# Encoder block with adaptive normalization, retention, latent attention and gated feed-forward

A Trainium2 kernel in Tile, and a series of changes to it. Each change is traced through the code, then its result is given.

The kernel runs one block over 256 tokens as a Python list of steps that `run` walks, loading up to three weight or modulation tiles ahead through the six `stg` slots. Weights of the projections and the feed-forward, and the activations they multiply, are split into high and low F32R halves, and three matmuls per product accumulate in eight PSUM banks of tag `bank`. Modulation vectors come from `ada_set`, either on the tensor engine in four 32-row partial sums or on the vector engine in an `ada_acc` tile. Large activations share the eight `m8` slots, and pool `mid` gives way to pool `ffn` during the feed-forward's first gate chunk. Semaphores and slots are derived by the framework from the tile accesses in program order.

## The inputs

The reference program's inputs, by name, type and shape:

~~~text
x: float32 [1, 256, 2048]
c: float32 [1, 2048]
positions: int32 [1, 256]
ada_w: float32 [1, 2048, 12288]
ada_b: float32 [1, 12288]
norm1_w: float32 [1, 2048]
w_in: float32 [1, 2048, 5184]
ret_decay: float32 [1, 2, 8]
ret_gn_w: float32 [1, 1024]
ret_gn_b: float32 [1, 1024]
mla_q_norm_w: float32 [1, 512]
w_uq: float32 [1, 512, 1536]
mla_kv_norm_w: float32 [1, 512]
w_ukv: float32 [1, 512, 2048]
mla_out_w: float32 [1, 1024]
w_o: float32 [1, 2048, 2048]
norm2_w: float32 [1, 2048]
w_gate: float32 [1, 2048, 5632]
w_up: float32 [1, 2048, 5632]
w_down: float32 [1, 5632, 2048]
final_norm_w: float32 [2048]
~~~

## The kernel

This version passes the check below.

~~~python
from contextlib import ExitStack
import concourse.bass as bass
import concourse.tile as tile
from concourse import mybir
from concourse.masks import make_identity
from concourse._compat import with_exitstack
F32 = mybir.dt.float32
F32R = mybir.dt.float32r
I32 = mybir.dt.int32
AF = mybir.ActivationFunctionType
ALU = mybir.AluOpType
AX = mybir.AxisListType
P = 128
T = 256
NB = T // P
D = 2048
KT = D // P
DFF = 5632
FT = DFF // P
H = 8
CH = 512
EPS = 1e-6
ROPE_BASE = 10000.0
C_C, C_ADAB, C_N1, C_N2, C_QN, C_KVN, C_OW = 0, 16, 112, 128, 144, 148, 152
N_COLS = 160
R_GA, R_GF, R_GNW, R_GNB, R_FW, R_RD, R_FREQ = 0, 2048, 4096, 5120, 6144, 8192, 8208
N_ROWS = 8304
SH_A, SC_A, GT_A, SH_F, SC_F, GT_F = range(6)
CHUNKS = [("cq", 4096, [512]), ("ck", 4608, [288]), ("ck", 4896, [288])] + [
    (n, 1024 * i + 512 * j, [512]) for j in range(2) for i, n in enumerate("qkvg")
]
WIDE = [("cq", 4096, [512]), ("ck", 4608, [288, 288])] + [(n, 1024 * i, [512, 512]) for i, n in enumerate("qkvg")]
BASE = {"q": 0, "k": 1024, "v": 2048, "g": 3072, "cq": 4096, "ck": 4608}
GROUPS = [(0, 2), (2, 4), (6, 4), (10, 6)]
ADA_PE = "01101101100101"
LEAD = [1, 1, 2, 2, 2, 2, 2]
ADA_PE2 = "011000110101"
ADA_RATE = 0.8
ADA_AHEAD = 4
LOOK = 2
N_FILL = 0
PE_DELAY = 2
DVE_DELAY = 1
@with_exitstack
def encoder_block(ctx: ExitStack, tc: tile.TileContext, x, cols, rows, pos, ada_w, w_in, w_uq, w_ukv, w_o,
                  w_gate, w_up, w_down, out):
    nc = tc.nc
    V, S, G, PE, SY = nc.vector, nc.scalar, nc.gpsimd, nc.tensor, nc.sync
    const = ctx.enter_context(tc.tile_pool(name="const", bufs=1))
    wp = ctx.enter_context(tc.tile_pool(name="wp", bufs=1))
    big = ctx.enter_context(tc.tile_pool(name="big", bufs=8))
    ps = ctx.enter_context(tc.tile_pool(name="ps", bufs=8, space=bass.MemoryType.PSUM))
    def bank():
        return ps.tile([P, 512], F32, name="bank")
    def pairs(b):
        return b.rearrange("p (k t) -> p k t", k=2)
    ident = const.tile([P, P], F32, name="ident")
    make_identity(nc, ident)
    ones = const.tile([P, P], F32, name="ones")
    G.memset(ones, 1.0)
    col = const.tile([P, N_COLS], F32, name="col")
    SY.dma_start(col, cols)
    mod = const.tile([P, 6 * KT], F32, name="mod")
    gain_a = const.tile([P, KT], F32, name="gain_a")
    gain_f = const.tile([P, KT], F32, name="gain_f")
    stat = const.tile([P, 64], F32, name="stat")
    c_act = const.tile([P, KT], F32, name="c_act")
    c_pad = const.tile([P, KT, 32], F32, name="c_pad")
    def rsqrt(o, sums, scale):
        V.tensor_scalar(out=o, in0=sums, scalar1=scale, scalar2=EPS, op0=ALU.mult, op1=ALU.add)
        S.activation(o, o, AF.Sqrt)
        V.reciprocal(o, o)
    def split_weights(src):
        k, n = src.shape
        kt = k // P
        stg = wp.tile([P, kt * n], F32, name="stg", tag="stg", bufs=6)
        SY.dma_start(stg.rearrange("p (k n) -> p k n", k=kt), src.rearrange("(k p) n -> p k n", p=P))
        hi = wp.tile([P, kt * n], F32R, name="whi", tag="whi", bufs=3)
        S.copy(hi, stg)
        lo = wp.tile([P, kt * n], F32R, name="wlo", tag="wlo", bufs=3)
        V.tensor_tensor(lo, stg, hi.bitcast(F32), op=ALU.subtract)
        return hi.rearrange("p (k n) -> p k n", k=kt), lo.rearrange("p (k n) -> p k n", k=kt)
    def mm_tokens(o, a, k, tb, whi, wlo, first, last):
        ah = a[:, k, tb * P:(tb + 1) * P]
        al = a[:, k, T + tb * P:T + (tb + 1) * P]
        PE.matmul(o, lhsT=ah, rhs=whi, start=first, stop=False)
        PE.matmul(o, lhsT=ah, rhs=wlo, start=False, stop=False)
        PE.matmul(o, lhsT=al, rhs=whi, start=False, stop=last)
    def mm_feats(o, a, k, whi, wlo, first, last):
        xh, xl = a[:, k, 0:T], a[:, k, T:2 * T]
        PE.matmul(o, lhsT=whi, rhs=xh, start=first, stop=False)
        PE.matmul(o, lhsT=whi, rhs=xl, start=False, stop=False)
        PE.matmul(o, lhsT=wlo, rhs=xh, start=False, stop=last)
    def split_scaled(dst, k, src, scale, bias, tmp):
        S.activation(tmp, src, AF.Identity, bias=bias, scale=scale)
        S.activation(dst[:, k, 0:T], src, AF.Identity, bias=bias, scale=scale)
        V.tensor_tensor(dst[:, k, T:2 * T], tmp, dst[:, k, 0:T].bitcast(F32), op=ALU.subtract)
    def turn(b, j, tb, src):
        PE.transpose(b[:, j, tb * P:(tb + 1) * P], src, ident)
    def run(steps):
        ahead = [i for i, s in enumerate(steps) if s[0] != "f"]
        tiles, nxt, held = {}, 0, 0
        for i, s in enumerate(steps):
            while nxt < len(ahead) and (ahead[nxt] <= i or len(tiles) + held <= LOOK):
                j = ahead[nxt]
                kind, arg = steps[j][:2]
                tiles[j] = split_weights(arg) if kind == "w" else arg()
                nxt += 1
            if s[0] == "f":
                s[1]()
            elif s[0] == "w":
                held = held + 1 if s[2](*tiles.pop(i)) else 0
            else:
                s[2](tiles.pop(i))
    def f(fn, *args):
        return ("f", lambda: fn(*args))
    late = {}
    def ada_set(pool, sec, k0, nk, rowdst, on_pe):
        n = nk * P
        kk = {1: 8, 2: 4, 3: 2, 4: 2}[nk]
        acc = {}
        def acc_tile():
            return (pool or late["pool"]).tile([P, n], F32, name="ada_acc", tag="ada_acc", bufs=2 if pool else 1, padded_shape=[P, 512])
        def load(t):
            w = wp.tile([P, kk, n], F32, name="stg", tag="stg", bufs=6)
            c0 = sec * D + k0 * P
            SY.dma_start(w, ada_w[t * kk * P:(t + 1) * kk * P, c0:c0 + n].rearrange("(k p) n -> p k n", p=P))
            return w
        def body(t, w):
            if t == 0:
                acc["t"] = bank() if on_pe else acc_tile()
            a = acc["t"]
            for j in range(kk):
                k = t * kk + j
                if on_pe:
                    q = 32 * (k % 4)
                    PE.matmul(a[q:q + 32, 0:n], lhsT=c_pad[:, k], rhs=w[:, j], start=k < 4, stop=k >= KT - 4)
                elif k == 0:
                    V.tensor_scalar(out=a, in0=w[:, j], scalar1=c_act[:, 0:1], scalar2=None, op0=ALU.mult)
                else:
                    V.scalar_tensor_tensor(out=a, in0=w[:, j], scalar=c_act[:, k:k + 1], in1=a, op0=ALU.mult, op1=ALU.add)
        def finish():
            a = acc["t"]
            if on_pe:
                b, a = a, acc_tile()
                S.copy(a, b[:, 0:n])
            acc["a"] = a
            if rowdst is not None:
                r0 = (R_GA if sec == GT_A else R_GF) + k0 * P
                br = wp.tile([1, n], F32, name="bias_row", tag="stg", bufs=6)
                SY.dma_start(br, rows[:, r0:r0 + n])
                V.tensor_tensor(a[0:1, :], a[0:1, :], br, op=ALU.add)
        def spread():
            a = acc["a"]
            b = bank()
            if rowdst is not None:
                PE.matmul(b[:, 0:n], lhsT=ones, rhs=a, start=True, stop=True)
                S.copy(rowdst()[:, k0 * P:k0 * P + n], b[:, 0:n])
                return
            for j in range(nk):
                PE.transpose(b[:, j * P:(j + 1) * P], a[:, j * P:(j + 1) * P], ident)
            ks = slice(sec * KT + k0, sec * KT + k0 + nk)
            m = mod[:, ks]
            parts = b[:, 0:n].rearrange("p (j q) -> p j q", q=P)
            V.tensor_reduce(out=m, in_=parts[:, :, ::32] if on_pe else parts, axis=AX.X, op=ALU.add)
            V.tensor_tensor(m, m, col[:, C_ADAB + ks.start:C_ADAB + ks.stop], op=ALU.add)
            if sec in (SC_A, SC_F):
                g, nw = (gain_a, C_N1) if sec == SC_A else (gain_f, C_N2)
                V.scalar_tensor_tensor(out=g[:, k0:k0 + nk], in0=m, scalar=1.0, in1=col[:, nw + k0:nw + k0 + nk], op0=ALU.add, op1=ALU.mult)
        loads = [("a", lambda t=t: load(t), lambda w, t=t: body(t, w)) for t in range(KT // kk)]
        return loads, [("f", finish), ("f", spread)]
    def ada_stream(pool, sets):
        units, late = [], []
        for st in sets:
            loads, ends = ada_set(pool, *st)
            for u in loads:
                e = [fs for n, fs in late if n == 0]
                late = [(n - 1, fs) for n, fs in late if n > 0]
                units.append([u] + [y for fs in e for y in fs])
            late.append((PE_DELAY if st[-1] else DVE_DELAY, ends))
        if units:
            units.append([y for _, fs in late for y in fs])
        return units
    mid_cm = tc.tile_pool(name="mid", bufs=1)
    mid = mid_cm.__enter__()
    xt = [big.tile([P, D], F32, name="xt", tag="m8") for _ in range(NB)]
    for tb in range(NB):
        SY.dma_start(xt[tb], x[tb * P:(tb + 1) * P, :])
    S.activation(c_act, col[:, C_C:C_C + KT], AF.Silu)
    G.memset(c_pad, 0.0)
    V.tensor_copy(c_pad[:, :, 0:1], c_act.unsqueeze(2))
    xnT = [big.tile([P, KT // 2, T], F32, name="xnT", tag="m8") for _ in range(2)]
    def norm_x():
        for tb in range(NB):
            sq = big.tile([P, D], F32, name="sq", tag="m8")
            S.activation(sq, xt[tb], AF.Square, accum_out=stat[:, tb:tb + 1])
        rsqrt(stat[:, 2:4], stat[:, 0:2], 1.0 / D)
        for tb in range(NB):
            V.tensor_scalar(out=xt[tb], in0=xt[tb], scalar1=stat[:, 2 + tb:3 + tb], scalar2=None, op0=ALU.mult)
    def turn_x(k):
        b = pairs(bank())
        for j in range(2):
            for tb in range(NB):
                turn(b, j, tb, xt[tb][:, (k + j) * P:(k + j + 1) * P])
        S.copy(xnT[k // 8][:, k % 8:k % 8 + 2, :], b)
    post = mid.tile([P, NB], I32, name="post")
    posf = mid.tile([P, NB], F32, name="posf")
    freq = mid.tile([P, 96], F32, name="freq")
    sc_t = mid.tile([P, NB, 2, 96], F32, name="sc_t")
    C1 = 6.28125
    C2 = 1.9350051879882812e-3
    C3 = 3.01991598196748e-7
    TWO_PI = 6.283185307179586
    PI_IN = 3.1415925
    def rotary_tables():
        SY.dma_start(post, pos)
        SY.dma_start(freq, rows[:, R_FREQ:R_FREQ + 96].partition_broadcast(P))
        V.tensor_copy(posf, post)
        for tb in range(NB):
            a = mid.tile([P, 96], F32, name="ang", tag="ang", bufs=2)
            n = mid.tile([P, 96], F32, name="turns", tag="turns", bufs=2)
            V.tensor_scalar(out=a, in0=freq, scalar1=posf[:, tb:tb + 1], scalar2=None, op0=ALU.mult)
            for magic in (1.5 * 2.0 ** 34, 1.5 * 2.0 ** 23):
                V.tensor_scalar(out=n, in0=a, scalar1=1.0 / TWO_PI, scalar2=magic, op0=ALU.mult, op1=ALU.add)
                V.tensor_scalar(out=n, in0=n, scalar1=magic, scalar2=None, op0=ALU.subtract)
                for cc in (C1, C2, C3):
                    V.scalar_tensor_tensor(out=a, in0=n, scalar=-cc, in1=a, op0=ALU.mult, op1=ALU.add)
            V.tensor_scalar(out=sc_t[:, tb, 0], in0=a, scalar1=PI_IN, scalar2=-PI_IN, op0=ALU.min, op1=ALU.max)
            V.tensor_scalar(out=a, in0=a, scalar1=TWO_PI / 4, scalar2=None, op0=ALU.add)
            V.tensor_scalar(out=n, in0=a, scalar1=TWO_PI / 2, scalar2=-TWO_PI, op0=ALU.is_gt, op1=ALU.mult)
            V.tensor_tensor(a, a, n, op=ALU.add)
            V.tensor_scalar(out=sc_t[:, tb, 1], in0=a, scalar1=PI_IN, scalar2=-PI_IN, op0=ALU.min, op1=ALU.max)
        S.activation(sc_t, sc_t, AF.Sin)
    def rope(o, src, tb, heads, half, f0, tmp):
        s = src.rearrange("p (h u d) -> p h u d", h=heads, u=2)
        r = o.rearrange("p (h u d) -> p h u d", h=heads, u=2)
        tm = tmp.rearrange("p (h u d) -> p h u d", h=heads, u=2)
        sin = sc_t[:, tb, 0, f0:f0 + half].unsqueeze(1).broadcast_to([P, heads, half])
        cos = sc_t[:, tb, 1, f0:f0 + half].unsqueeze(1).broadcast_to([P, heads, half])
        V.tensor_tensor(tm[:, :, 0], s[:, :, 1], sin, op=ALU.mult)
        V.tensor_tensor(tm[:, :, 1], s[:, :, 0], sin, op=ALU.mult)
        for u in range(2):
            V.tensor_tensor(r[:, :, u], s[:, :, u], cos, op=ALU.mult)
        V.tensor_tensor(r[:, :, 0], r[:, :, 0], tm[:, :, 0], op=ALU.subtract)
        V.tensor_tensor(r[:, :, 1], r[:, :, 1], tm[:, :, 1], op=ALU.add)
    gate_a = mid.tile([P, D], F32, name="gate_a")
    pacc = {n: mid.tile([P, NB, 1024], F32, name=f"acc_{n}") for n in "qkvg"}
    pacc["cq"] = mid.tile([P, NB, 512], F32, name="acc_cq")
    pacc["ck"] = mid.tile([P, NB, 576], F32, name="acc_ck")
    h1 = {}
    def project(gi, name, c0, widths):
        k0, nk = GROUPS[gi]
        st = {}
        def body(kp, whi, wlo):
            kw = min(2, nk - kp)
            if kp == 0:
                st["o"] = [[bank() for _ in range(NB)] for _ in widths]
            o = st["o"]
            for j in range(kw):
                for i, n in enumerate(widths):
                    ns = slice(sum(widths[:i]), sum(widths[:i]) + n)
                    for tb in range(NB):
                        mm_tokens(o[i][tb][:, 0:n], h1[gi][(kp + j) // 4], (kp + j) % 4, tb, whi[:, j, ns], wlo[:, j, ns], kp + j == 0, kp + j == nk - 1)
            if kp + kw < nk:
                return
            d0 = c0 - BASE[name]
            for i, n in enumerate(widths):
                for tb in range(NB):
                    d = pacc[name][:, tb, d0:d0 + n]
                    if gi == 0:
                        S.copy(d, o[i][tb][:, 0:n])
                    else:
                        V.tensor_tensor(d, d, o[i][tb][:, 0:n], op=ALU.add)
                d0 += n
        return [
            ("w", w_in[(k0 + kp) * P:(k0 + min(kp + 2, nk)) * P, c0:c0 + sum(widths)], lambda hi, lo, kp=kp: body(kp, hi, lo))
            for kp in range(0, nk, 2)
        ]
    def build_h1(gi):
        k0, nk = GROUPS[gi]
        h1[gi] = []
        for j in range(nk):
            k = k0 + j
            if j % 4 == 0:
                h1[gi].append(big.tile([P, 4, 2 * T], F32R, name="actt", tag="m8"))
            tmp = mid.tile([P, T], F32, name="hfull", tag="hfull", bufs=2)
            split_scaled(h1[gi][j // 4], j % 4, xnT[k // 8][:, k % 8, :], gain_a[:, k:k + 1], mod[:, SH_A * KT + k:SH_A * KT + k + 1], tmp)
    steps = [f(norm_x)]
    for u in ada_stream(mid, [(SC_A, *GROUPS[0], None, True), (SH_A, *GROUPS[0], None, True)]):
        steps += u
    steps += [f(turn_x, 0), f(build_h1, 0)]
    for gi, (k0, nk) in enumerate(GROUPS[:-1]):
        g0, gn_ = GROUPS[gi + 1]
        units = ada_stream(mid, [
            (sec, k, min(4, g0 + gn_ - k), None, ADA_PE[2 * gi + i] == "1") for k in range(g0, g0 + gn_, 4) for i, sec in enumerate((SC_A, SH_A))
        ])
        chunks = WIDE if nk == 1 else CHUNKS
        ws = [w for c in chunks for w in project(gi, *c)]
        lead = len(ws) - LEAD[gi]
        used = 0
        for i, w in enumerate(ws):
            steps.append(w)
            want = len(units) if i + 1 >= lead else len(units) * (i + 1) // lead
            for u in units[used:want]:
                steps += u
            used = max(used, want)
            if i == min(lead, len(ws) - 1):
                steps.append(f(build_h1, gi + 1))
            if gi == 0 and 2 * (i + 1) < KT:
                steps.append(f(turn_x, 2 * (i + 1)))
            if gi == 0 and i == len(ws) - 1:
                steps += [f(turn_x, k) for k in range(2 * len(ws) + 2, KT, 2)]
        if gi == 2:
            steps.append(f(rotary_tables))
    last = len(GROUPS) - 1
    lat = {}
    def lat_stats(name, s0):
        a = pacc[name]
        for tb in range(NB):
            sq = mid.tile([P, 512], F32, name="sq5", tag="sq5", bufs=2)
            S.activation(sq, a[:, tb, 0:512], AF.Square, accum_out=stat[:, s0 + tb:s0 + tb + 1])
        rsqrt(stat[:, s0 + 2:s0 + 4], stat[:, s0:s0 + 2], 1.0 / 512)
        for tb in range(NB):
            V.tensor_scalar(out=a[:, tb, 0:512], in0=a[:, tb, 0:512], scalar1=stat[:, s0 + 2 + tb:s0 + 3 + tb], scalar2=None, op0=ALU.mult)
    def lat_turn(name, cw):
        a = pacc[name]
        lat[name] = big.tile([P, 4, 2 * T], F32R, name=f"lat_{name}", tag="m8")
        for g in range(2):
            b = pairs(bank())
            for j in range(2):
                for tb in range(NB):
                    turn(b, j, tb, a[:, tb, (2 * g + j) * P:(2 * g + j + 1) * P])
            for j in range(2):
                k = 2 * g + j
                tmp = mid.tile([P, T], F32, name="hfull", tag="hfull", bufs=2)
                split_scaled(lat[name], k, b[:, j], col[:, cw + k:cw + k + 1], 0.0, tmp)
    krd = mid.tile([P, NB, 2, 64], F32, name="krd")
    krT = mid.tile([P, T], F32, name="krT")
    def kr_rope():
        for tb in range(NB):
            tmp = mid.tile([P, 512], F32, name="rtmp", tag="sq5", bufs=2)
            rope(krd[:, tb, 0], pacc["ck"][:, tb, 512:576], tb, 1, 32, 64, tmp[:, 0:64])
            V.tensor_copy(krd[:, tb, 1], krd[:, tb, 0])
    def kr_turn():
        b = pairs(bank())
        for tb in range(NB):
            turn(b, 0, tb, krd[:, tb].rearrange("p a d -> p (a d)"))
        S.copy(krT, b[:, 0])
    m = {}
    def mla_tiles():
        for n in ("qnT", "knT"):
            m[n] = big.tile([P, H, T], F32, name=n, tag="m8")
        m["v"] = big.tile([P, NB, 1024], F32, name="vm", tag="m8")
        m["att"] = big.tile([P, NB, 1024], F32, name="att", tag="m8")
    qrT = mid.tile([P, 4, T], F32, name="qrT")
    def up_q(hf):
        st = {}
        def body(k, whi, wlo):
            if k == 0:
                st["n"] = [pairs(bank()) for _ in range(2)]
                st["r"] = [bank() for _ in range(NB)]
            wh = whi.rearrange("p k (h d) -> p (k h) d", d=192)
            wl = wlo.rearrange("p k (h d) -> p (k h) d", d=192)
            for h in range(4):
                mm_feats(st["n"][h // 2][:, h % 2], lat["cq"], k, wh[:, h, 0:P], wl[:, h, 0:P], k == 0 and h % 2 == 0, k == 3 and h % 2 == 1)
            for tb in range(NB):
                mm_tokens(st["r"][tb][:, 0:T], lat["cq"], k, tb, wh[:, :, P:192], wl[:, :, P:192], k == 0, k == 3)
        def roll():
            st["qr"] = []
            for tb in range(NB):
                qs = mid.tile([P, T], F32, name="qs", tag="hfull", bufs=2)
                S.copy(qs, st["r"][tb][:, 0:T])
                qr = mid.tile([P, 512], F32, name="qr", tag="sq5", bufs=2)
                rope(qr[:, 0:T], qs, tb, 4, 32, 64, qr[:, T:2 * T])
                st["qr"].append(qr)
            for i in range(2):
                S.copy(m["qnT"][:, hf * 4 + 2 * i:hf * 4 + 2 * i + 2], st["n"][i])
        def turned():
            tr = pairs(bank())
            for tb in range(NB):
                for g in range(2):
                    turn(tr, g, tb, st["qr"][tb][:, g * P:(g + 1) * P])
            S.copy(qrT[:, hf * 2:hf * 2 + 2], tr)
        ws = [("w", w_uq[k * P:(k + 1) * P, hf * 768:(hf + 1) * 768], lambda hi, lo, k=k: body(k, hi, lo)) for k in range(4)]
        return ws + [f(roll)], [f(turned)]
    def up_kv(hf):
        st = {}
        def body(k, whi, wlo):
            if k == 0:
                st["n"] = [pairs(bank()) for _ in range(2)]
                st["v"] = [bank() for _ in range(NB)]
            wh = whi.rearrange("p k (h d) -> p (k h) d", d=256)
            wl = wlo.rearrange("p k (h d) -> p (k h) d", d=256)
            for h in range(4):
                mm_feats(st["n"][h // 2][:, h % 2], lat["ck"], k, wh[:, h, 0:P], wl[:, h, 0:P], k == 0 and h % 2 == 0, k == 3 and h % 2 == 1)
            for tb in range(NB):
                mm_tokens(st["v"][tb], lat["ck"], k, tb, wh[:, :, P:256], wl[:, :, P:256], k == 0, k == 3)
            if k == 3:
                for i in range(2):
                    S.copy(m["knT"][:, hf * 4 + 2 * i:hf * 4 + 2 * i + 2], st["n"][i])
                for tb in range(NB):
                    S.copy(m["v"][:, tb, hf * 512:(hf + 1) * 512], st["v"][tb])
        return [("w", w_ukv[k * P:(k + 1) * P, hf * 1024:(hf + 1) * 1024], lambda hi, lo, k=k: body(k, hi, lo)) for k in range(4)]
    scale_m = 192.0 ** -0.5
    mla = {}
    def mla_scores(h):
        p0 = (h % 2) * 64
        sc = pairs(bank())
        for tb in range(NB):
            ts = slice(tb * P, (tb + 1) * P)
            PE.matmul(sc[:, tb], lhsT=m["qnT"][:, h, ts], rhs=m["knT"][:, h, :], start=True, stop=False)
            PE.matmul(sc[:, tb], lhsT=qrT[p0:p0 + 64, h // 2, ts], rhs=krT[p0:p0 + 64, :], start=False, stop=True)
        st = mid.tile([P, 8], F32, name="st", tag="st", bufs=4)
        V.tensor_reduce(out=st[:, 0:2], in_=sc, axis=AX.X, op=ALU.max)
        V.tensor_scalar(out=st[:, 2:4], in0=st[:, 0:2], scalar1=-scale_m, scalar2=None, op0=ALU.mult)
        p = mid.tile([P, NB, T], F32, name="prob", tag="prob", bufs=2)
        for tb in range(NB):
            S.activation(p[:, tb], sc[:, tb], AF.Exp, bias=st[:, 2 + tb:3 + tb], scale=scale_m, accum_out=st[:, 4 + tb:5 + tb])
        V.reciprocal(st[:, 6:8], st[:, 4:6])
        mla[h] = [st, p]
    def mla_turn(h):
        tr = pairs(bank())
        for tb in range(NB):
            for sb in range(NB):
                turn(tr, sb, tb, mla[h][1][:, tb, sb * P:(sb + 1) * P])
        pT = mid.tile([P, NB, T], F32, name="probT", tag="probT", bufs=2)
        S.copy(pT, tr)
        mla[h].append(pT)
    def mla_out(h):
        st, _, pT = mla.pop(h)
        o = bank()[:, 0:T].rearrange("p (b e) -> p b e", b=NB)
        for tb in range(NB):
            for sb in range(NB):
                PE.matmul(o[:, tb], lhsT=pT[:, sb, tb * P:(tb + 1) * P], rhs=m["v"][:, sb, h * P:(h + 1) * P], start=sb == 0, stop=sb == 1)
        for tb in range(NB):
            S.activation(m["att"][:, tb, h * P:(h + 1) * P], o[:, tb], AF.Copy, scale=st[:, 6 + tb:7 + tb])
    def mla_step(i):
        if i < H:
            mla_scores(i)
        if 1 <= i <= H:
            mla_turn(i - 1)
        if 2 <= i:
            mla_out(i - 2)
    mixed = {}
    def mla_stats():
        att = m["att"]
        for tb in range(NB):
            for hf in range(2):
                sq = mid.tile([P, 512], F32, name="sq5", tag="sq5", bufs=2)
                S.activation(sq, att[:, tb, hf * 512:(hf + 1) * 512], AF.Square, accum_out=stat[:, 12 + 2 * tb + hf:13 + 2 * tb + hf])
        V.tensor_reduce(out=stat[:, 16:18], in_=stat[:, 12:16].rearrange("p (b h) -> p b h", b=NB), axis=AX.X, op=ALU.add)
        rsqrt(stat[:, 18:20], stat[:, 16:18], 1.0 / 1024)
        for tb in range(NB):
            V.tensor_scalar(out=att[:, tb], in0=att[:, tb], scalar1=stat[:, 18 + tb:19 + tb], scalar2=None, op0=ALU.mult)
    def mla_pack(hf):
        mixed[2 + hf] = big.tile([P, 4, 2 * T], F32R, name="actt", tag="m8")
        for h in range(4 * hf, 4 * hf + 4, 2):
            b = pairs(bank())
            for j in range(2):
                for tb in range(NB):
                    turn(b, j, tb, m["att"][:, tb, (h + j) * P:(h + j + 1) * P])
            for j in range(2):
                tmp = mid.tile([P, T], F32, name="hfull", tag="hfull", bufs=2)
                split_scaled(mixed[2 + hf], (h + j) % 4, b[:, j], col[:, C_OW + h + j:C_OW + h + j + 1], 0.0, tmp)
    dist = mid.tile([P, 384], F32, name="dist")
    lg = mid.tile([P, 16], F32, name="lg")
    gnst = mid.tile([P, NB, H, 2], F32, name="gnst")
    scale_r = 128.0 ** -0.5
    qkT, roped, ret = {}, {}, {}
    y, gn = pacc["q"], pacc["k"]
    def ret_tables():
        ii = mid.tile([P, 384], I32, name="ii", tag="rout", bufs=2)
        G.iota(ii, pattern=[[1, 384]], base=-P, channel_multiplier=-1)
        V.tensor_copy(dist, ii)
        SY.dma_start(lg, rows[:, R_RD:R_RD + 16].partition_broadcast(P))
        S.activation(lg, lg, AF.Exp)
        V.tensor_scalar(out=lg[:, 0:8], in0=lg[:, 0:8], scalar1=-1.0, scalar2=None, op0=ALU.mult)
    def ret_rope(name, hf):
        roped[name] = []
        for tb in range(NB):
            tmp = mid.tile([P, 512], F32, name="rtmp", tag="sq5", bufs=2)
            r = mid.tile([P, 512], F32, name="rout", tag="rout", bufs=2)
            rope(r, pacc[name][:, tb, hf * 512:(hf + 1) * 512], tb, 4, 64, 0, tmp)
            roped[name].append(r)
    def ret_turn(name, hf):
        if hf == 0:
            qkT[name] = big.tile([P, H, T], F32, name=name + "T", tag="m8")
        for g in range(2):
            b = pairs(bank())
            for j in range(2):
                for tb in range(NB):
                    turn(b, j, tb, roped[name][tb][:, (2 * g + j) * P:(2 * g + j + 1) * P])
            S.copy(qkT[name][:, hf * 4 + 2 * g:hf * 4 + 2 * g + 2], b)
    def ret_scores(h):
        dec = mid.tile([P, 384], F32, name="dec", tag="dec", bufs=2)
        V.tensor_scalar(out=dec, in0=dist, scalar1=lg[:, h:h + 1], scalar2=None, op0=ALU.mult)
        V.scalar_tensor_tensor(out=dec, in0=dist, scalar=lg[:, 8 + h:9 + h], in1=dec, op0=ALU.mult, op1=ALU.min)
        S.activation(dec, dec, AF.Exp)
        sc = pairs(bank())
        for sb in range(NB):
            PE.matmul(sc[:, sb], lhsT=qkT["k"][:, h, sb * P:(sb + 1) * P], rhs=qkT["q"][:, h, :], start=True, stop=True)
        pT = mid.tile([P, NB, T], F32, name="rP", tag="prob", bufs=2)
        for sb in range(NB):
            V.scalar_tensor_tensor(out=pT[:, sb], in0=sc[:, sb], scalar=scale_r, in1=dec[:, P - sb * P:P - sb * P + T], op0=ALU.mult, op1=ALU.mult)
        ret[h] = pT
    def ret_out(h):
        pT = ret.pop(h)
        o = bank()[:, 0:T].rearrange("p (b e) -> p b e", b=NB)
        for tb in range(NB):
            for sb in range(NB):
                PE.matmul(o[:, tb], lhsT=pT[:, sb, tb * P:(tb + 1) * P], rhs=pacc["v"][:, sb, h * P:(h + 1) * P], start=sb == 0, stop=sb == 1)
        for tb in range(NB):
            bs = mid.tile([P, 6], F32, name="bs", tag="bs", bufs=4)
            V.bn_stats(out=bs, in_=o[:, tb])
            V.bn_aggr(out=gnst[:, tb, h], in_=bs)
        S.copy(y[:, :, h * P:(h + 1) * P], o)
    def gn_rows():
        SY.dma_start(gn, rows[:, R_GNW:R_GNW + 2048].rearrange("a (u n) -> a u n", u=2).partition_broadcast(P))
    def swish():
        for tb in range(NB):
            a = pacc["g"][:, tb]
            S.activation(a, a, AF.Silu)
    def ret_norm(hf):
        hs = slice(4 * hf, 4 * hf + 4)
        fs = slice(hf * 512, (hf + 1) * 512)
        mean, var = gnst[:, :, hs, 0], gnst[:, :, hs, 1]
        rsqrt(var, var, 1.0)
        V.scalar_tensor_tensor(out=mean, in0=mean, scalar=-1.0, in1=var, op0=ALU.mult, op1=ALU.mult)
        for tb in range(NB):
            for h in range(4 * hf, 4 * hf + 4):
                yy = y[:, tb, h * P:(h + 1) * P]
                S.activation(yy, yy, AF.Identity, bias=gnst[:, tb, h, 0:1], scale=gnst[:, tb, h, 1:2])
            V.tensor_tensor(y[:, tb, fs], y[:, tb, fs], gn[:, 0, fs], op=ALU.mult)
            V.tensor_tensor(y[:, tb, fs], y[:, tb, fs], gn[:, 1, fs], op=ALU.add)
            V.tensor_tensor(y[:, tb, fs], y[:, tb, fs], pacc["g"][:, tb, fs], op=ALU.mult)
    def ret_pack(hf):
        mixed[hf] = big.tile([P, 4, 2 * T], F32R, name="actt", tag="m8")
        for g in range(2):
            b = pairs(bank())
            for j in range(2):
                h = 4 * hf + 2 * g + j
                for tb in range(NB):
                    turn(b, j, tb, y[:, tb, h * P:(h + 1) * P])
            hs = slice(2 * g, 2 * g + 2)
            S.copy(mixed[hf][:, hs, 0:T], b)
            V.tensor_tensor(mixed[hf][:, hs, T:2 * T], b, mixed[hf][:, hs, 0:T].bitcast(F32), op=ALU.subtract)
    x2 = {}
    x2T = [pacc[n].rearrange("p b (k t) -> p (b k) t", t=T) for n in "vg"]
    def out_proj(k0):
        def chunk(n):
            st = {}
            cs = slice(n * CH, (n + 1) * CH)
            def evac(tb, o):
                if k0:
                    if n == 0:
                        x2[tb] = big.tile([P, D], F32, name=f"x2_{tb}", tag="m8")
                    S.copy(x2[tb][:, cs], o)
                    return
                xc = pacc["cq"][:, tb]
                SY.dma_start(xc, x[tb * P:(tb + 1) * P, cs])
                d = x2[tb][:, cs]
                V.tensor_tensor(d, d, o, op=ALU.add)
                V.tensor_tensor(d, d, gate_a[:, cs], op=ALU.mult)
                V.tensor_tensor(d, d, xc, op=ALU.add)
                sq = mid.tile([P, 512], F32, name="sq5", tag="sq5", bufs=2)
                S.activation(sq, d, AF.Square, accum_out=stat[:, 20 + 4 * tb + n:21 + 4 * tb + n])
            def body(k, whi, wlo):
                if k == k0:
                    st["o"] = [bank() for _ in range(NB)]
                    st["w"] = []
                st["w"].append((k, whi, wlo))
                if n == 3 and not k0 and k in (2, 4):
                    return True
                for tb in range(NB):
                    for q, hi, lo in st["w"]:
                        for j in range(2):
                            mm_tokens(st["o"][tb], mixed[q // 4], q % 4 + j, tb, hi[:, j], lo[:, j], q + j == k0, q + j == k0 + 7)
                    if k == k0 + 6:
                        evac(tb, st["o"][tb])
                st["w"] = []
            return [("w", w_o[k * P:(k + 2) * P, cs], lambda hi, lo, k=k: body(k, hi, lo)) for k in range(k0, k0 + 8, 2)]
        return [chunk(n) for n in range(4)]
    def turn_x2(n):
        for g in range(2):
            k = 4 * n + 2 * g
            b = pairs(bank())
            for j in range(2):
                for tb in range(NB):
                    turn(b, j, tb, x2[tb][:, (k + j) * P:(k + j + 1) * P])
            S.copy(x2T[k // 8][:, k % 8:k % 8 + 2], b)
    rstd_b = mid.tile([P, T], F32, name="rstd_b")
    def norm_x2():
        V.tensor_reduce(out=stat[:, 28:30], in_=stat[:, 20:28].rearrange("p (b n) -> p b n", b=NB), axis=AX.X, op=ALU.add)
        rsqrt(stat[:, 30:32], stat[:, 28:30], 1.0 / D)
        b = bank()
        for tb in range(NB):
            dg = mid.tile([P, P], F32, name="dg", tag="dg", bufs=2)
            V.tensor_scalar(out=dg, in0=ident, scalar1=stat[:, 30 + tb:31 + tb], scalar2=None, op0=ALU.mult)
            PE.matmul(b[:, tb * P:(tb + 1) * P], lhsT=ones, rhs=dg, start=True, stop=True)
        S.copy(rstd_b, b[:, 0:T])
    h2 = {}
    def build_h2(k):
        if k % 4 == 0:
            h2[k // 4] = big.tile([P, 4, 2 * T], F32R, name="actt", tag="m8")
        v = x2T[k // 8][:, k % 8:k % 8 + 2]
        V.tensor_tensor(v, v, rstd_b.unsqueeze(1).broadcast_to([P, 2, T]), op=ALU.mult)
        for j in range(2):
            tmp = mid.tile([P, T], F32, name="hfull", tag="hfull", bufs=2)
            split_scaled(h2[k // 4], k % 4 + j, v[:, j], gain_f[:, k + j:k + j + 1], mod[:, SH_F * KT + k + j:SH_F * KT + k + j + 1], tmp)
    plan = []
    first = [project(last, *c) for c in CHUNKS]
    filler = [w for c in first[3:] for w in c]
    def fill(n):
        for _ in range(min(n, len(filler))):
            plan.append(filler.pop(0))
    for c in first[:3]:
        plan += c
    plan += [f(lat_stats, "cq", 4), f(lat_stats, "ck", 8), f(kr_rope)]
    fill(3)
    plan += [f(mla_tiles), f(lat_turn, "cq", C_QN), f(lat_turn, "ck", C_KVN), f(kr_turn)]
    fill(2)
    q0, q0t = up_q(0)
    q1, q1t = up_q(1)
    plan += q0 + up_kv(0) + q0t
    for i in range(4):
        plan.append(f(mla_step, i))
        fill(1)
    plan += [f(ret_tables), f(ret_rope, "q", 0)] + q1 + [f(ret_turn, "q", 0), f(ret_rope, "k", 0)] + up_kv(1) + q1t + [f(ret_turn, "k", 0)]
    for i in range(4, H + 2):
        plan.append(f(mla_step, i))
        fill(1)
    plan.append(f(ret_rope, "q", 1))
    fill(len(filler))
    plan.append(f(swish))
    plan += [f(mla_stats), f(ret_scores, 0), f(ret_turn, "q", 1), f(ret_rope, "k", 1), f(ret_scores, 1), f(ret_out, 0), f(mla_pack, 0)]
    plan += [f(ret_turn, "k", 1), f(gn_rows), f(mla_pack, 1)]
    filler += [w for c in out_proj(8) for w in c]
    for h in range(2, H):
        plan.append(f(ret_scores, h))
        fill(1)
        plan.append(f(ret_out, h - 1))
        fill(1)
        if h == 5:
            plan.append(f(ret_norm, 0))
    plan += [f(ret_out, H - 1), f(ret_pack, 0), f(ret_norm, 1)]
    fill(len(filler))
    plan.append(f(ret_pack, 1))
    for n, c in enumerate(out_proj(0)):
        plan += c[:2]
        if n:
            plan.append(f(turn_x2, n - 1))
        plan += c[2:]
    units = ada_stream(mid, [
        (sec, 4 * i, 4, (lambda: gate_a) if sec == GT_A else None, ADA_PE2[4 * j + i] == "1")
        for j, sec in enumerate((GT_A, SC_F, SH_F)) for i in range(4)
    ])
    pe = dma = 0.0
    for s in plan:
        steps.append(s)
        if s[0] == "w":
            pe += 2.6
            dma += 1.5
        else:
            pe += 1.0
        for _ in range(2):
            if units and dma < pe * ADA_RATE + ADA_AHEAD:
                steps += units.pop(0)
                pe += 0.5
                dma += 1.5
    for u in units:
        steps += u
    def gate_f_tile():
        late["gate_f"] = big.tile([P, D], F32, name="gate_f", tag="m8")
    fill_f = ada_stream(mid, [(GT_F, 4 * i, 4, lambda: late["gate_f"], True) for i in range(N_FILL)])
    steps += [f(gate_f_tile)]
    for u in fill_f[:6]:
        steps += u
    steps += [f(turn_x2, 3), f(norm_x2)]
    for u in fill_f[6:]:
        steps += u
    def ffn_tiles():
        mid_cm.__exit__(None, None, None)
        late["pool"] = ctx.enter_context(tc.tile_pool(name="ffn", bufs=1))
        late["ap"] = late["pool"].tile([P, FT, 2 * T], F32R, name="ap")
    def sg_tile():
        late["sg"] = big.tile([P, 2, NB, CH], F32, name="sgs", tag="m8")
    def pack(j):
        for g in range(2):
            b = pairs(bank())
            ap = late["ap"]
            for i in range(2):
                for tb in range(NB):
                    turn(b, i, tb, late["sg"][:, j % 2, tb, (2 * g + i) * P:(2 * g + i + 1) * P])
            ks = slice(4 * j + 2 * g, 4 * j + 2 * g + 2)
            S.copy(ap[:, ks, 0:T], b)
            V.tensor_tensor(ap[:, ks, T:2 * T], b, ap[:, ks, 0:T].bitcast(F32), op=ALU.subtract)
    def gate_up(j, name, w):
        st = {}
        def body(kp, whi, wlo):
            if kp == 0:
                st["o"] = [bank() for _ in range(NB)]
            o = st["o"]
            for i in range(2):
                k = kp + i
                for tb in range(NB):
                    mm_tokens(o[tb], h2[k // 4], k % 4, tb, whi[:, i], wlo[:, i], k == 0, k == KT - 1)
            if kp < KT - 2:
                return
            for tb in range(NB):
                sg = late["sg"][:, j % 2, tb]
                if name == "g":
                    S.activation(sg, o[tb], AF.Silu)
                else:
                    V.tensor_tensor(sg, o[tb], sg, op=ALU.mult)
        cs = slice(j * CH, (j + 1) * CH)
        return [("w", w[kp * P:(kp + 2) * P, cs], lambda hi, lo, kp=kp: body(kp, hi, lo)) for kp in range(0, KT, 2)]
    units = ada_stream(None, [(GT_F, 4 * i, 4, lambda: late["gate_f"], False) for i in range(N_FILL, 4)])
    n_ch = DFF // CH
    for j in range(n_ch):
        ws = gate_up(j, "g", w_gate) + gate_up(j, "u", w_up)
        if j == 0:
            steps.append(f(build_h2, 0))
        for i, w in enumerate(ws):
            if j == 0 and i < 7:
                steps.append(f(build_h2, 2 * i + 2))
            if j == 0 and i == 7:
                steps += [f(ffn_tiles), f(sg_tile)]
            steps.append(w)
            if i == 2 and j:
                steps.append(f(pack, j - 1))
            if i % 5 == 4 and j and units:
                steps += units.pop(0)
    for u in units:
        steps += u
    def fw_tile():
        late["fw"] = big.tile([P, D], F32, name="fw", tag="m8")
        SY.dma_start(late["fw"], rows[:, R_FW:R_FW + D].partition_broadcast(P))
    def down(n):
        st = {}
        cs = slice(n * CH, (n + 1) * CH)
        def evac(tb):
            tmp = late["sg"][:, n % 2, tb]
            d = x2[tb][:, cs]
            V.tensor_tensor(tmp, st["o"][tb], late["gate_f"][:, cs], op=ALU.mult)
            V.tensor_tensor(d, d, tmp, op=ALU.add)
            S.activation(tmp, d, AF.Square, accum_out=stat[:, 32 + 4 * tb + n:33 + 4 * tb + n])
            V.tensor_tensor(d, d, late["fw"][:, cs], op=ALU.mult)
        def body(kp, whi, wlo):
            if kp == 0:
                st["o"] = [bank() for _ in range(NB)]
                st["w"] = []
            st["w"].append((kp, whi, wlo))
            if n == 3 and FT - 6 <= kp < FT - 2:
                return True
            for tb in range(NB):
                for q, hi, lo in st["w"]:
                    for i in range(2):
                        mm_tokens(st["o"][tb], late["ap"], q + i, tb, hi[:, i], lo[:, i], q + i == 0, q + i == FT - 1)
                if kp == FT - 2:
                    evac(tb)
                    if n == 3:
                        finish(tb)
            st["w"] = []
        return [("w", w_down[kp * P:(kp + 2) * P, cs], lambda hi, lo, kp=kp: body(kp, hi, lo)) for kp in range(0, FT, 2)]
    def finish(tb):
        s = stat[:, 40 + tb:41 + tb]
        V.tensor_reduce(out=s, in_=stat[:, 32 + 4 * tb:36 + 4 * tb], axis=AX.X, op=ALU.add)
        rsqrt(s, s, 1.0 / D)
        for n in range(4):
            cs = slice(n * CH, (n + 1) * CH)
            if n % 2:
                V.tensor_scalar(out=x2[tb][:, cs], in0=x2[tb][:, cs], scalar1=s, scalar2=None, op0=ALU.mult)
            else:
                S.activation(x2[tb][:, cs], x2[tb][:, cs], AF.Copy, scale=s)
            SY.dma_start(out[tb * P:(tb + 1) * P, cs], x2[tb][:, cs])
    for n in range(4):
        ws = down(n)
        if n == 0:
            steps += ws[:2] + [f(pack, n_ch - 1)] + ws[2:4] + [f(fw_tile)] + ws[4:]
        else:
            steps += ws
    run(steps)
def kernel(**inputs):
    import numpy as np
    import concourse.bacc as bacc
    from concourse.bass_utils import run_bass_kernel_spmd
    a = {k: np.asarray(v) for k, v in inputs.items()}
    def as_cols(v):
        return v.reshape(-1, P).T
    freqs = np.array(
        [ROPE_BASE ** (-2.0 * i / 128) for i in range(64)] + [ROPE_BASE ** (-2.0 * i / 64) for i in range(32)], np.float32
    )
    ab = a["ada_b"][0]
    cols = np.concatenate([as_cols(v) for v in (
        a["c"][0], ab, a["norm1_w"][0], a["norm2_w"][0], a["mla_q_norm_w"][0], a["mla_kv_norm_w"][0], a["mla_out_w"][0],
    )], axis=1)
    rows = np.concatenate([
        ab[GT_A * D:(GT_A + 1) * D], ab[GT_F * D:(GT_F + 1) * D], a["ret_gn_w"][0], a["ret_gn_b"][0], a["final_norm_w"],
        a["ret_decay"][0].reshape(-1), freqs,
    ])[None, :]
    arrays = {
        "x": a["x"][0], "cols": cols, "rows": rows, "pos": a["positions"][0].reshape(NB, P).T,
        "ada_w": a["ada_w"][0], "w_in": a["w_in"][0], "w_uq": a["w_uq"][0], "w_ukv": a["w_ukv"][0], "w_o": a["w_o"][0],
        "w_gate": a["w_gate"][0], "w_up": a["w_up"][0], "w_down": a["w_down"][0],
    }
    arrays = {k: np.ascontiguousarray(v) for k, v in arrays.items()}
    nc = bacc.Bacc("TRN2", target_bir_lowering=False, num_devices=1)
    aps = [nc.dram_tensor(f"in_{k}", v.shape, mybir.dt.from_np(v.dtype), kind="ExternalInput").ap() for k, v in arrays.items()]
    o = nc.dram_tensor("out", (T, D), F32, kind="ExternalOutput").ap()
    with tile.TileContext(nc) as tc:
        encoder_block(tc, *aps, o)
    r = run_bass_kernel_spmd(nc, [{f"in_{k}": v for k, v in arrays.items()}], core_ids=[0])
    return r.results[0]["out"][None]
~~~

## The check

Each version is built for the chip and then run in the instruction-level simulator with its race detector on. The run must end, and the outputs must be finite and agree with the reference within bounds. A version can fail by a data race (a PSUM bank conflict among them), a semaphore race, a deadlock, NaN or inf, wrong values, a read of memory that it has not written, or a refusal by the build. The simulator fills memory that was never written with NaN and refuses most reads of bytes that still belong to an earlier tile. Tile gives a tile its slot at its first write; tiles of one tag take their slots in the order in which the code first writes them, while other ready work may be reordered; a deadlock over slots is found when the kernel is built.

## Change 1, to the kernel above

This one passes the check and is taken as given; some later changes start from it.

~~~diff
--- before.py
+++ after.py
@@ -31,16 +31,16 @@
 ]
 WIDE = [("cq", 4096, [512]), ("ck", 4608, [288, 288])] + [(n, 1024 * i, [512, 512]) for i, n in enumerate("qkvg")]
 BASE = {"q": 0, "k": 1024, "v": 2048, "g": 3072, "cq": 4096, "ck": 4608}
-GROUPS = [(0, 2), (2, 4), (6, 4), (10, 6)]
-ADA_PE = "01101101100101"
-LEAD = [1, 1, 2, 2, 2, 2, 2]
-ADA_PE2 = "011000110101"
-ADA_RATE = 0.8
-ADA_AHEAD = 4
+GROUPS = [(0, 1), (1, 1), (2, 2), (4, 4), (8, 4), (12, 4)]
+ADA_PE = "1111111111"
+LEAD = [1, 1, 3, 3, 3]
+ADA_PE2 = "110110110110"
+ADA_RATE = 0.85
+ADA_AHEAD = 4.0
 LOOK = 2
-N_FILL = 0
-PE_DELAY = 2
-DVE_DELAY = 1
+N_FILL = 1
+PE_DELAY = 1
+DVE_DELAY = 3
 @with_exitstack
 def encoder_block(ctx: ExitStack, tc: tile.TileContext, x, cols, rows, pos, ada_w, w_in, w_uq, w_ukv, w_o,
                   w_gate, w_up, w_down, out):
@@ -161,8 +161,7 @@
                 PE.transpose(b[:, j * P:(j + 1) * P], a[:, j * P:(j + 1) * P], ident)
             ks = slice(sec * KT + k0, sec * KT + k0 + nk)
             m = mod[:, ks]
-            parts = b[:, 0:n].rearrange("p (j q) -> p j q", q=P)
-            V.tensor_reduce(out=m, in_=parts[:, :, ::32] if on_pe else parts, axis=AX.X, op=ALU.add)
+            V.tensor_reduce(out=m, in_=b[:, 0:n].rearrange("p (j q) -> p j q", q=P), axis=AX.X, op=ALU.add)
             V.tensor_tensor(m, m, col[:, C_ADAB + ks.start:C_ADAB + ks.stop], op=ALU.add)
             if sec in (SC_A, SC_F):
                 g, nw = (gain_a, C_N1) if sec == SC_A else (gain_f, C_N2)
@@ -523,13 +522,12 @@
     def ret_norm(hf):
         hs = slice(4 * hf, 4 * hf + 4)
         fs = slice(hf * 512, (hf + 1) * 512)
-        mean, var = gnst[:, :, hs, 0], gnst[:, :, hs, 1]
+        var = gnst[:, :, hs, 1]
         rsqrt(var, var, 1.0)
-        V.scalar_tensor_tensor(out=mean, in0=mean, scalar=-1.0, in1=var, op0=ALU.mult, op1=ALU.mult)
         for tb in range(NB):
             for h in range(4 * hf, 4 * hf + 4):
                 yy = y[:, tb, h * P:(h + 1) * P]
-                S.activation(yy, yy, AF.Identity, bias=gnst[:, tb, h, 0:1], scale=gnst[:, tb, h, 1:2])
+                V.tensor_scalar(out=yy, in0=yy, scalar1=gnst[:, tb, h, 0:1], scalar2=gnst[:, tb, h, 1:2], op0=ALU.subtract, op1=ALU.mult)
             V.tensor_tensor(y[:, tb, fs], y[:, tb, fs], gn[:, 0, fs], op=ALU.mult)
             V.tensor_tensor(y[:, tb, fs], y[:, tb, fs], gn[:, 1, fs], op=ALU.add)
             V.tensor_tensor(y[:, tb, fs], y[:, tb, fs], pacc["g"][:, tb, fs], op=ALU.mult)
~~~

## Change 2, on top of change 1

~~~diff
--- before.py
+++ after.py
@@ -92,8 +92,11 @@
         PE.matmul(o, lhsT=whi, rhs=xl, start=False, stop=False)
         PE.matmul(o, lhsT=wlo, rhs=xh, start=False, stop=last)
     def split_scaled(dst, k, src, scale, bias, tmp):
-        S.activation(tmp, src, AF.Identity, bias=bias, scale=scale)
         S.activation(dst[:, k, 0:T], src, AF.Identity, bias=bias, scale=scale)
+        if isinstance(bias, float):
+            V.tensor_scalar(out=tmp, in0=src, scalar1=scale, scalar2=None, op0=ALU.mult)
+        else:
+            V.tensor_scalar(out=tmp, in0=src, scalar1=scale, scalar2=bias, op0=ALU.mult, op1=ALU.add)
         V.tensor_tensor(dst[:, k, T:2 * T], tmp, dst[:, k, 0:T].bitcast(F32), op=ALU.subtract)
     def turn(b, j, tb, src):
         PE.transpose(b[:, j, tb * P:(tb + 1) * P], src, ident)
~~~

The change computes `tmp` in `split_scaled` with `V.tensor_scalar` instead of a second `S.activation`, with a branch on whether `bias` is a float. Two things are to be checked: whether every caller's `bias` reaches the branch that applies it, and whether `tmp` agrees with the activation's value closely enough that `dst`'s high and low halves still sum to the scaled input.

`build_h1` and `build_h2` pass a column slice of `mod` as `bias`; `lat_turn` and `mla_pack` pass the literal `0.0`. `isinstance(bias, float)` is true only for the literal, where multiplying by `scale` alone loses nothing. The slices take the `else` branch, `op0=ALU.mult` with `scale` and `op1=ALU.add` with `bias`. Both are `[P, 1]` F32 columns, which meets the rule of the Trainium skill (VectorE: DVE Perf Modes) that two such scalars share a dtype. Every caller's bias is applied.

The activation writes the high half into `dst[:, k, 0:T]`, rounded to F32R. `tmp` is the F32 value from the vector engine, which rounds after the multiply and again after the add, so it can differ from the activation's fused value in the last bits. The last instruction subtracts the stored high half from `tmp`, so that difference lands in the low half. High plus low gives `tmp` back up to the F32R rounding of the low half, and `tmp` is the scaled and shifted source to F32 rounding.

Verdict: it passes the check.

Result: the version passed the check.

## Change 3, to the kernel above

~~~diff
--- before.py
+++ after.py
@@ -38,6 +38,9 @@
 ADA_RATE = 0.8
 ADA_AHEAD = 4
 LOOK = 2
+FILL_A = [3, 2]
+FILL_M = [1, 1, 1, 1, 1, 1, 1, 1, 1, 1]
+FILL_R = [1, 1, 1, 1, 1, 1, 1, 1, 1, 1, 1, 1]
 N_FILL = 0
 PE_DELAY = 2
 DVE_DELAY = 1
@@ -616,19 +619,19 @@
     for c in first[:3]:
         plan += c
     plan += [f(lat_stats, "cq", 4), f(lat_stats, "ck", 8), f(kr_rope)]
-    fill(3)
+    fill(FILL_A[0])
     plan += [f(mla_tiles), f(lat_turn, "cq", C_QN), f(lat_turn, "ck", C_KVN), f(kr_turn)]
-    fill(2)
+    fill(FILL_A[1])
     q0, q0t = up_q(0)
     q1, q1t = up_q(1)
     plan += q0 + up_kv(0) + q0t
     for i in range(4):
         plan.append(f(mla_step, i))
-        fill(1)
+        fill(FILL_M[i])
     plan += [f(ret_tables), f(ret_rope, "q", 0)] + q1 + [f(ret_turn, "q", 0), f(ret_rope, "k", 0)] + up_kv(1) + q1t + [f(ret_turn, "k", 0)]
     for i in range(4, H + 2):
         plan.append(f(mla_step, i))
-        fill(1)
+        fill(FILL_M[i])
     plan.append(f(ret_rope, "q", 1))
     fill(len(filler))
     plan.append(f(swish))
@@ -637,9 +640,9 @@
     filler += [w for c in out_proj(8) for w in c]
     for h in range(2, H):
         plan.append(f(ret_scores, h))
-        fill(1)
+        fill(FILL_R[2 * h - 4])
         plan.append(f(ret_out, h - 1))
-        fill(1)
+        fill(FILL_R[2 * h - 3])
         if h == 5:
             plan.append(f(ret_norm, 0))
     plan += [f(ret_out, H - 1), f(ret_pack, 0), f(ret_norm, 1)]
@@ -768,11 +771,16 @@
         rsqrt(s, s, 1.0 / D)
         for n in range(4):
             cs = slice(n * CH, (n + 1) * CH)
-            if n % 2:
-                V.tensor_scalar(out=x2[tb][:, cs], in0=x2[tb][:, cs], scalar1=s, scalar2=None, op0=ALU.mult)
+            d = x2[tb][:, cs]
+            if n == 3:
+                V.scalar_tensor_tensor(out=d, in0=d, scalar=s, in1=late["fw"][:, cs], op0=ALU.mult, op1=ALU.mult)
+            elif n == 2 and tb == 0:
+                V.tensor_scalar(out=d, in0=d, scalar1=s, scalar2=None, op0=ALU.mult)
+            elif n == 1 and tb == 1:
+                V.tensor_scalar(out=d, in0=d, scalar1=s, scalar2=None, op0=ALU.mult)
             else:
-                S.activation(x2[tb][:, cs], x2[tb][:, cs], AF.Copy, scale=s)
-            SY.dma_start(out[tb * P:(tb + 1) * P, cs], x2[tb][:, cs])
+                S.activation(d, d, AF.Copy, scale=s)
+            SY.dma_start(out[tb * P:(tb + 1) * P, cs], d)
     for n in range(4):
         ws = down(n)
         if n == 0:
~~~

The change replaces fixed `fill` counts with lists, and in `finish` redistributes the final scaling between engines, with `late["fw"]` as a factor for `n == 3`. Two things are to be checked: whether the `FILL_A`, `FILL_M` and `FILL_R` indices stay in range and give the intended counts, and whether each chunk of `x2[tb]` is multiplied by `late["fw"]` exactly once across `evac` and `finish`.

`FILL_A` has 2 entries, read at 0 and 1. `FILL_M` has 10, read at `i` = 0 to 3 and 4 to 9. `FILL_R` has 12, and `2 * h - 4` and `2 * h - 3` for `h` = 2 to 7 run from 0 to 11. The counts are 3 and 2, then all ones, so 15 projection steps are placed by these calls and the remaining 9 of 24 by `fill(len(filler))`. This place holds.

In `down`, the last `body` call of each `n` runs `evac(tb)`, and for `n == 3` then `finish(tb)`. The last line of `evac`, `V.tensor_tensor(d, d, late["fw"][:, cs], op=ALU.mult)`, has no condition, so all four chunks of `x2[tb]` already carry the weight when `finish` starts.

`finish` scales chunks 0, 1 and 2 by `s` only. For chunk 3 its `V.scalar_tensor_tensor` multiplies by `s` and by `late["fw"][:, cs]` again. Columns 1536 to 2047 of both token blocks hold x·s·fw·fw, which differs from x·s·fw wherever the final norm weight is not one.

Verdict: it gives wrong values.

Result: the version gave wrong values.

~~~text
output 0 (1, 256, 2048): relative error 9.703e-01 (under 2e-2 is asked for); farthest at (0, 161, 1910): 81.77760314941406 for 27.198755264282227
~~~

## Change 4, on top of change 1

~~~diff
--- before.py
+++ after.py
@@ -161,7 +161,8 @@
                 PE.transpose(b[:, j * P:(j + 1) * P], a[:, j * P:(j + 1) * P], ident)
             ks = slice(sec * KT + k0, sec * KT + k0 + nk)
             m = mod[:, ks]
-            V.tensor_reduce(out=m, in_=b[:, 0:n].rearrange("p (j q) -> p j q", q=P), axis=AX.X, op=ALU.add)
+            parts = b[:, 0:n].rearrange("p (j q) -> p j q", q=P)
+            V.tensor_reduce(out=m, in_=parts[:, :, ::32] if on_pe else parts, axis=AX.X, op=ALU.add)
             V.tensor_tensor(m, m, col[:, C_ADAB + ks.start:C_ADAB + ks.stop], op=ALU.add)
             if sec in (SC_A, SC_F):
                 g, nw = (gain_a, C_N1) if sec == SC_A else (gain_f, C_N2)
@@ -522,12 +523,13 @@
     def ret_norm(hf):
         hs = slice(4 * hf, 4 * hf + 4)
         fs = slice(hf * 512, (hf + 1) * 512)
-        var = gnst[:, :, hs, 1]
+        mean, var = gnst[:, :, hs, 0], gnst[:, :, hs, 1]
         rsqrt(var, var, 1.0)
+        V.scalar_tensor_tensor(out=mean, in0=mean, scalar=-1.0, in1=var, op0=ALU.mult, op1=ALU.mult)
         for tb in range(NB):
             for h in range(4 * hf, 4 * hf + 4):
                 yy = y[:, tb, h * P:(h + 1) * P]
-                V.tensor_scalar(out=yy, in0=yy, scalar1=gnst[:, tb, h, 0:1], scalar2=gnst[:, tb, h, 1:2], op0=ALU.subtract, op1=ALU.mult)
+                S.activation(yy, yy, AF.Identity, bias=gnst[:, tb, h, 0:1], scale=gnst[:, tb, h, 1:2])
             V.tensor_tensor(y[:, tb, fs], y[:, tb, fs], gn[:, 0, fs], op=ALU.mult)
             V.tensor_tensor(y[:, tb, fs], y[:, tb, fs], gn[:, 1, fs], op=ALU.add)
             V.tensor_tensor(y[:, tb, fs], y[:, tb, fs], pacc["g"][:, tb, fs], op=ALU.mult)
~~~

The change reduces only every 32nd transposed column when `on_pe` is set, and normalizes retention heads with an `AF.Identity` activation whose bias is the rewritten `mean`. Two things are to be checked: whether the strided `parts` view covers every column that holds a partial sum, and whether `mean` and `var` in `gnst` hold the bias and scale that the activation needs when it reads them.

An `on_pe` set multiplies by `c_pad[:, k]`, whose columns 1 to 31 are zero, into rows from `q = 32 * (k % 4)`. Its partial sums stand in rows 0, 32, 64 and 96 of `a`. After the transpose they are columns 0, 32, 64 and 96 of each 128-wide block, and `parts[:, :, ::32]` takes those four. A vector set has sums in all 128 rows and reduces the whole of `parts`. Nothing is missed in either form.

`V.bn_aggr` leaves mean u and variance per head. `rsqrt` turns the variance into r, and the `V.scalar_tensor_tensor` after it reads that r and stores -u·r over the mean. `ret_norm` covers heads 0 to 3 for `hf` 0 and 4 to 7 for `hf` 1, so each mean is rewritten once.

By the Trainium skill (ScalarE: Activation LUTs) an activation computes `func(scale * in + bias)`. With Identity, scale r and bias -u·r it gives (y - u)·r. Its reads of `gnst` come after both writes in program order, and the dependencies follow that order.

Verdict: it passes the check.

Result: the version passed the check.

## Change 5, on top of change 2

~~~diff
--- before.py
+++ after.py
@@ -252,9 +252,9 @@
     h1 = {}
     def project(gi, name, c0, widths):
         k0, nk = GROUPS[gi]
+        kw = min(2, nk)
         st = {}
         def body(kp, whi, wlo):
-            kw = min(2, nk - kp)
             if kp == 0:
                 st["o"] = [[bank() for _ in range(NB)] for _ in widths]
             o = st["o"]
@@ -275,7 +275,7 @@
                         V.tensor_tensor(d, d, o[i][tb][:, 0:n], op=ALU.add)
                 d0 += n
         return [
-            ("w", w_in[(k0 + kp) * P:(k0 + min(kp + 2, nk)) * P, c0:c0 + sum(widths)], lambda hi, lo, kp=kp: body(kp, hi, lo))
+            ("w", w_in[(k0 + kp) * P:(k0 + kp + kw) * P, c0:c0 + sum(widths)], lambda hi, lo, kp=kp: body(kp, hi, lo))
             for kp in range(0, nk, 2)
         ]
     def build_h1(gi):
~~~

The change computes `kw` once per `project` call as `min(2, nk)` and uses it for both the `w_in` slice and the loop in `body`. Two things are to be checked: whether every `nk` in `GROUPS` divides into steps of exactly `kw` row blocks, and whether `body` still reaches its evacuation, with the last matmul marked `last`, at the final `kp` of each group.

`GROUPS` here has `nk` = 1, 1, 2, 4, 4 and 4, so `kw = min(2, nk)` is 1 for the first two groups and 2 for the rest. `range(0, nk, 2)` gives `kp` = 0 for `nk` 1 and 2, and 0 and 2 for `nk` 4. The slice ends at row block `k0 + kp + kw`: one block for `nk` 1, two for `nk` 2, two and two for `nk` 4. No slice enters the next group, and `whi[:, j]` with `j < kw` stays within what `split_weights` made.

`body` only reads `kw` now, so it takes the value from `project`. `if kp + kw < nk` compares 1 with 1, 2 with 2, and for `nk` 4 first 2 with 4, then 4 with 4. The evacuation is skipped only at `kp` 0 of the 4-block groups. `kp + j == nk - 1` is met at `j` = 0 for `nk` 1, and at `j` = 1 of the final `kp` otherwise, so each bank gets its `last` matmul just before it is read.

Verdict: it passes the check.

Result: the version passed the check.

## Change 6, to the kernel above

~~~diff
--- before.py
+++ after.py
@@ -92,8 +92,11 @@
         PE.matmul(o, lhsT=whi, rhs=xl, start=False, stop=False)
         PE.matmul(o, lhsT=wlo, rhs=xh, start=False, stop=last)
     def split_scaled(dst, k, src, scale, bias, tmp):
-        S.activation(tmp, src, AF.Identity, bias=bias, scale=scale)
         S.activation(dst[:, k, 0:T], src, AF.Identity, bias=bias, scale=scale)
+        if isinstance(bias, float):
+            V.tensor_scalar(out=tmp, in0=src, scalar1=scale, scalar2=None, op0=ALU.mult)
+        else:
+            V.tensor_scalar(out=tmp, in0=src, scalar1=scale, scalar2=bias, op0=ALU.mult, op1=ALU.add)
         V.tensor_tensor(dst[:, k, T:2 * T], tmp, dst[:, k, 0:T].bitcast(F32), op=ALU.subtract)
     def turn(b, j, tb, src):
         PE.transpose(b[:, j, tb * P:(tb + 1) * P], src, ident)
@@ -161,8 +164,7 @@
                 PE.transpose(b[:, j * P:(j + 1) * P], a[:, j * P:(j + 1) * P], ident)
             ks = slice(sec * KT + k0, sec * KT + k0 + nk)
             m = mod[:, ks]
-            parts = b[:, 0:n].rearrange("p (j q) -> p j q", q=P)
-            V.tensor_reduce(out=m, in_=parts[:, :, ::32] if on_pe else parts, axis=AX.X, op=ALU.add)
+            V.tensor_reduce(out=m, in_=b[:, 0:n].rearrange("p (j q) -> p j q", q=P), axis=AX.X, op=ALU.add)
             V.tensor_tensor(m, m, col[:, C_ADAB + ks.start:C_ADAB + ks.stop], op=ALU.add)
             if sec in (SC_A, SC_F):
                 g, nw = (gain_a, C_N1) if sec == SC_A else (gain_f, C_N2)
@@ -523,13 +525,12 @@
     def ret_norm(hf):
         hs = slice(4 * hf, 4 * hf + 4)
         fs = slice(hf * 512, (hf + 1) * 512)
-        mean, var = gnst[:, :, hs, 0], gnst[:, :, hs, 1]
+        var = gnst[:, :, hs, 1]
         rsqrt(var, var, 1.0)
-        V.scalar_tensor_tensor(out=mean, in0=mean, scalar=-1.0, in1=var, op0=ALU.mult, op1=ALU.mult)
         for tb in range(NB):
             for h in range(4 * hf, 4 * hf + 4):
                 yy = y[:, tb, h * P:(h + 1) * P]
-                S.activation(yy, yy, AF.Identity, bias=gnst[:, tb, h, 0:1], scale=gnst[:, tb, h, 1:2])
+                V.tensor_scalar(out=yy, in0=yy, scalar1=gnst[:, tb, h, 0:1], scalar2=gnst[:, tb, h, 1:2], op0=ALU.subtract, op1=ALU.mult)
             V.tensor_tensor(y[:, tb, fs], y[:, tb, fs], gn[:, 0, fs], op=ALU.mult)
             V.tensor_tensor(y[:, tb, fs], y[:, tb, fs], gn[:, 1, fs], op=ALU.add)
             V.tensor_tensor(y[:, tb, fs], y[:, tb, fs], pacc["g"][:, tb, fs], op=ALU.mult)
~~~

The change computes `tmp` in `split_scaled` on the vector engine, reduces over every transposed column for all sets, and normalizes heads with `V.tensor_scalar` from the raw mean. Two things are to be checked: whether all rows of `a` outside the partial sums are zero when `on_pe` is set, and whether `tmp` equals the scaled, biased source for both forms of `bias`.

Four 32-row matmul groups, at `q` = 0, 32, 64 and 96, fill all 128 rows of an `on_pe` bank. Each has its own `start=k < 4`, and by the Trainium skill (PSUM — Partial Sum Buffer) that clears only the quadrants the matmul writes. `c_pad` is zero outside column 0, so 31 rows of each quadrant are written zeros. `S.copy(a, b[:, 0:n])` carries them over, and summing 128 transposed columns gives the four partial sums.

`lat_turn` and `mla_pack` pass `0.0`, a float, and get `src` times `scale`. `build_h1` and `build_h2` pass a slice of `mod` and get multiply then add. `tmp` is the scaled, biased source in F32 in both forms, and the low half is `tmp` minus the high half actually stored, so the halves sum to `tmp` up to the F32R rounding of the low half.

In `ret_norm` only `var` is rewritten, by `rsqrt`. `gnst[:, tb, h, 0:1]` keeps the mean from `V.bn_aggr`, and subtract then multiply gives (y - mean) times the reciprocal root, which is the head's normalization.

Verdict: it passes the check.

Result: the version passed the check.

## Change 7, on top of change 6

~~~diff
--- before.py
+++ after.py
@@ -164,7 +164,8 @@
                 PE.transpose(b[:, j * P:(j + 1) * P], a[:, j * P:(j + 1) * P], ident)
             ks = slice(sec * KT + k0, sec * KT + k0 + nk)
             m = mod[:, ks]
-            V.tensor_reduce(out=m, in_=b[:, 0:n].rearrange("p (j q) -> p j q", q=P), axis=AX.X, op=ALU.add)
+            parts = b[:, 0:n].rearrange("p (j q) -> p j q", q=P)
+            V.tensor_reduce(out=m, in_=parts[:, :, ::32] if on_pe else parts, axis=AX.X, op=ALU.add)
             V.tensor_tensor(m, m, col[:, C_ADAB + ks.start:C_ADAB + ks.stop], op=ALU.add)
             if sec in (SC_A, SC_F):
                 g, nw = (gain_a, C_N1) if sec == SC_A else (gain_f, C_N2)
@@ -525,8 +526,9 @@
     def ret_norm(hf):
         hs = slice(4 * hf, 4 * hf + 4)
         fs = slice(hf * 512, (hf + 1) * 512)
-        var = gnst[:, :, hs, 1]
+        mean, var = gnst[:, :, hs, 0], gnst[:, :, hs, 1]
         rsqrt(var, var, 1.0)
+        V.scalar_tensor_tensor(out=mean, in0=mean, scalar=-1.0, in1=var, op0=ALU.mult, op1=ALU.mult)
         for tb in range(NB):
             for h in range(4 * hf, 4 * hf + 4):
                 yy = y[:, tb, h * P:(h + 1) * P]
~~~

The change makes the `on_pe` reduction read every 32nd column, and adds an instruction in `ret_norm` that rewrites `mean` as its negated product with `var`. Two things are to be checked: whether the form of `mean` left in `gnst` matches the subtract and multiply that the per-head `V.tensor_scalar` performs, and whether the strided `parts` view includes every partial sum.

`V.bn_aggr` writes mean u and variance of a head into `gnst[:, tb, h]`. `rsqrt(var, var, 1.0)` makes the variance r. The added `V.scalar_tensor_tensor` multiplies the mean by -1.0 and by `var`, so `gnst[:, tb, h, 0:1]` holds -u·r when the head loop starts. That loop still issues `V.tensor_scalar` with `op0=ALU.subtract` on `scalar1` and `op1=ALU.mult` on `scalar2`.

The instruction gives (y - (-u·r))·r, which is (y + u·r)·r. Normalization asks for (y - u)·r, so each element of a head is off by u·r·(1 + r). The means of the retention heads are in general not zero. The error goes through `gn`, the swish gate, `ret_pack` and `out_proj(0)` to `x2`, and from there to `out`.

The other place holds. With `c_pad` nonzero only in column 0, the partial sums of an `on_pe` set are rows 0, 32, 64 and 96 of `a`, and `parts[:, :, ::32]` reads those four columns after the transpose. Vector sets reduce all 128. The wrong values come from `ret_norm` alone.

Verdict: it gives wrong values.

Result: the version gave wrong values.

~~~text
output 0 (1, 256, 2048): relative error 1.178e-01 (under 2e-2 is asked for); farthest at (0, 29, 1910): -10.10008716583252 for -5.745197296142578
~~~

## Change 8, to the kernel above

~~~diff
--- before.py
+++ after.py
@@ -655,6 +655,7 @@
         for j, sec in enumerate((GT_A, SC_F, SH_F)) for i in range(4)
     ])
     pe = dma = 0.0
+    steps.append(("f", lambda: SY.dma_start(gate_a, rows[:, R_GA:R_GA + D].partition_broadcast(P))))
     for s in plan:
         steps.append(s)
         if s[0] == "w":
@@ -671,6 +672,7 @@
         steps += u
     def gate_f_tile():
         late["gate_f"] = big.tile([P, D], F32, name="gate_f", tag="m8")
+        SY.dma_start(late["gate_f"], rows[:, R_GF:R_GF + D].partition_broadcast(P))
     fill_f = ada_stream(mid, [(GT_F, 4 * i, 4, lambda: late["gate_f"], True) for i in range(N_FILL)])
     steps += [f(gate_f_tile)]
     for u in fill_f[:6]:
@@ -751,7 +753,7 @@
                 st["w"] = []
             st["w"].append((kp, whi, wlo))
             if n == 3 and FT - 6 <= kp < FT - 2:
-                return True
+                return
             for tb in range(NB):
                 for q, hi, lo in st["w"]:
                     for i in range(2):
~~~

The change adds broadcast DMA loads of bias rows into `gate_a` and `late["gate_f"]`, and makes `down`'s `body` return nothing while it defers weights. Two things are to be checked: whether the gates hold their bias exactly once when `evac` reads them, with `gate_f`'s earlier first write leaving `m8` slots, and whether `run`'s lookahead never needs more `whi` and `wlo` slots than exist.

The four `GT_A` sets start at `k0` = 0, 4, 8, 12. For each, `finish` adds `bias_row` to row 0 of `a`, and the `S.copy` in `spread` overwrites 512 columns of `gate_a`. Together they replace all 2048 broadcast columns, so the bias stands once. They end with the 34th unit, and the 65 weight steps ahead of `out_proj(0)` alone admit 38 under `ADA_RATE` and `ADA_AHEAD`. The four `GT_F` sets overwrite `gate_f` likewise, ahead of `down`.

`gate_f` is now first written after the last read of the `mixed` tiles. Two `x2_` tiles, `gate_f`, four `h2` tiles and `sgs` make 8 `m8` slots, and `fw` follows the last read of `h2`.

With `FT` = 44, `body` defers at `kp` 38 and 40 for `n == 3` and leaves `held` at 0. `run` has then already split 38, 40 and 42, three tiles for three `whi` and three `wlo` slots. `kp` 42 is the last weight step of all, so `nxt < len(ahead)` is false and no fourth split is made.

Verdict: it passes the check.

Result: the version passed the check.
